# A change to a kernel

A Trainium2 kernel in Tile. Each change is traced through the code before it is run; then its result is given, and at the end why.

## The inputs

From the reference program:

~~~python
D_MODEL = 1024
BATCH = 1
SEQ = 512
DEPTH = 2
SSM_HEAD_DIM = 64
SSM_HEADS = D_MODEL // SSM_HEAD_DIM
SSM_WIDTH = SSM_HEADS * SSM_HEAD_DIM
SSM_GROUPS = 2
SSM_STATE = 128
SSM_CONV = 7
SSM_CHUNK = 128
ATTN_HEAD_DIM = 64
ATTN_HEADS = D_MODEL // ATTN_HEAD_DIM
ATTN_KV_HEADS = ATTN_HEADS // 4
ATTN_WIDTH = ATTN_HEADS * ATTN_HEAD_DIM
KV_WIDTH = ATTN_KV_HEADS * ATTN_HEAD_DIM
WINDOW = 128
ATTN_BLOCK = 128
KEY_SPAN = ATTN_BLOCK + 2 * WINDOW
REL_BUCKETS = 32
REL_MAX_DIST = 128
MIX_WIDTH = SSM_WIDTH + ATTN_WIDTH
D_FF = 256 * ((8 * D_MODEL // 3 + 255) // 256)
FFN_CONV = 3
NORM_EPS = 1e-6
BC_WIDTH = SSM_GROUPS * SSM_STATE
CONV_CH = SSM_WIDTH + 2 * BC_WIDTH
Z_END = SSM_WIDTH
XBC_END = Z_END + CONV_CH
DT_END = XBC_END + 2 * SSM_HEADS
Q_END = DT_END + ATTN_WIDTH
K_END = Q_END + KV_WIDTH
IN_COLS = K_END + KV_WIDTH
kernel_name = "hymba_ssd_swa_convffn_encoder"
_drawn_inputs = setup_inputs
def setup_inputs(seed: int = 0) -> dict:
    key = jax.random.key(seed)
    ks = jax.random.split(key, 20)
    f32 = jnp.float32
    def nrm(k, shape, scale):
        return jax.random.normal(k, shape, f32) * scale
    dt0 = jnp.exp(jax.random.uniform(ks[6], (DEPTH, 2, SSM_HEADS), f32,
                                     math.log(1e-3), math.log(1e-1)))
    return {
        "x": nrm(ks[0], (BATCH, SEQ, D_MODEL), 1.0),
        "rel_bias": nrm(ks[1], (REL_BUCKETS, ATTN_HEADS), 0.5),
        "norm1_w": 1.0 + nrm(ks[2], (DEPTH, D_MODEL), 0.05),
        "w_in": nrm(ks[3], (DEPTH, D_MODEL, IN_COLS), D_MODEL ** -0.5),
        "conv_w": nrm(ks[4], (DEPTH, SSM_CONV, CONV_CH), SSM_CONV ** -0.5),
        "conv_b": nrm(ks[5], (DEPTH, CONV_CH), 0.01),
        "dt_bias": dt0 + jnp.log(-jnp.expm1(-dt0)),
        "a_log": jnp.log(jax.random.uniform(ks[7], (DEPTH, 2, SSM_HEADS), f32, 1.0, 16.0)),
        "d_skip": 1.0 + nrm(ks[8], (DEPTH, SSM_HEADS), 0.1),
        "ssm_norm_w": 1.0 + nrm(ks[9], (DEPTH, SSM_WIDTH), 0.05),
        "attn_sink": nrm(ks[10], (DEPTH, ATTN_HEADS), 0.5),
        "w_out": nrm(ks[11], (DEPTH, MIX_WIDTH, D_MODEL), MIX_WIDTH ** -0.5),
        "norm2_w": 1.0 + nrm(ks[12], (DEPTH, D_MODEL), 0.05),
        "w_up": nrm(ks[13], (DEPTH, D_MODEL, 2 * D_FF), D_MODEL ** -0.5),
        "ffn_conv_w": nrm(ks[14], (DEPTH, FFN_CONV, D_FF), FFN_CONV ** -0.5),
        "ffn_conv_b": nrm(ks[15], (DEPTH, D_FF), 0.01),
        "w_down": nrm(ks[16], (DEPTH, D_FF, D_MODEL), D_FF ** -0.5),
        "final_norm_w": 1.0 + nrm(ks[17], (D_MODEL,), 0.05),
    }
def setup_inputs(seed=0):
    import zlib
    import numpy as np
    out = dict(_drawn_inputs(seed))
    spreads = {}
    factors = {'conv_b': 3.829, 'attn_sink': 8.0, 'ffn_conv_b': 8.0}
    for name, (base, spread) in spreads.items():
        noise = np.random.default_rng([zlib.crc32(name.encode()), seed]).standard_normal(out[name].shape)
        drawn = base * np.exp(spread * noise) if base else spread * noise
        out[name] = __import__('jax').numpy.asarray(drawn.astype(out[name].dtype))
    for name, factor in factors.items():
        out[name] = (out[name] * factor).astype(out[name].dtype)
    return out
~~~

## The kernel

This version passes the check below. Parts that the changes do not touch are left out, as marked.

~~~python
from contextlib import ExitStack
import concourse.bass as bass
import concourse.tile as tile
from concourse import mybir
from concourse._compat import with_exitstack
F32 = mybir.dt.float32
F32R = mybir.dt.float32r
AF = mybir.ActivationFunctionType
ALU = mybir.AluOpType
PSUM = bass.MemoryType.PSUM
DRAM = bass.MemoryType.DRAM
P = 128
L = 512
NT = L // P
D = 1024
KT = D // P
DEPTH = 2
GROUPS = 2
GH = 8
HD = 64
SSM_W = 1024
X0 = 1024
# ... lines 23 to 28 left out
NKV = 4
FF = 2816
FT = FF // P
SPAN = 384
NEG = -1.0e30
EPS = 1e-6
LAG = 2
TAIL = 3
WBUF = 3
RBUF = 3
RATE_A = 1.2
RATE_S = 1.4
# ... lines 41 to 64 left out
):
    nc = tc.nc
    mm, turn128 = nc.tensor.matmul, nc.tensor.transpose
    V, S, G = nc.vector, nc.scalar, nc.gpsimd
    def f(ap):
        return ap.bitcast(F32)
    def pool(name, **kw):
        return tc.tile_pool(name=name, **kw)
# ... lines 73 to 77 left out
    smp = ctx.enter_context(pool("small", bufs=4))
# ... lines 79 to 82 left out
    def nm(s):
        uid[0] += 1
        return f"{s}_{uid[0]}"
    def dense_bank():
        return psd.tile([P, 512], F32, tag="d", name=nm("pd"))
    def small_bank():
        return pss.tile([P, 512], F32, tag="s", name=nm("psm"))
# ... lines 90 to 94 left out
    def take(key):
        idx = order[key]
        with tc.high_priority():
            prep_split(idx + WBUF)
            prep_raw(idx + WBUF + RBUF - 1)
        return splits.pop(key)
    def kcols(w, kt0, nkt, c0, ncol):
        return w[kt0 * P : (kt0 + nkt) * P, c0 : c0 + ncol].rearrange("(k p) c -> p k c", p=P)
    def multi_unit(w, kt0, nkt, cols):
        tot = sum(c[1] for c in cols)
        pieces = []
        off = 0
        for c0, ncol in cols:
            pieces.append((kt0, nkt, c0, ncol, off, tot))
            off += ncol
        return pieces
    def prep_raw(n):
        while pos["raw"] < min(n, len(units)):
            key, (w, pieces) = units[pos["raw"]]
            raw = rawp.tile([P, 1024], F32, tag="raw", name=nm("raw"))
            for kt0, nkt, c0, ncol, off, pitch in pieces:
                dst = raw[:, : nkt * pitch].rearrange("p (k c) -> p k c", k=nkt)
                nc.sync.dma_start(dst[:, :, off : off + ncol], kcols(w, kt0, nkt, c0, ncol))
            raws[key] = raw
            pos["raw"] += 1
    def prep_split(n):
        while pos["split"] < min(n, len(units)):
            prep_raw(pos["split"] + 1)
            key, (w, pieces) = units[pos["split"]]
            used = pieces[0][1] * pieces[0][5]
            raw = raws.pop(key)
            hi = wp.tile([P, 1024], F32R, tag="whi", name=nm("whi"))
            lo = wp.tile([P, 1024], F32R, tag="wlo", name=nm("wlo"))
            S.copy(hi[:, :used], raw[:, :used])
            V.tensor_tensor(lo[:, :used], raw[:, :used], f(hi[:, :used]), ALU.subtract)
            splits[key] = (hi, lo)
            pos["split"] += 1
    def add_unit(key, w, kt0, nkt, cols):
        order[key] = len(units)
        units.append((key, (w, multi_unit(w, kt0, nkt, cols))))
# ... lines 135 to 138 left out
        def pair(name, cols):
            for j in range(2):
                add_unit((i, name, j), wi, 4 * j, 4, cols)
# ... lines 142 to 165 left out
    def tri(name, op, base, cm, step, src):
        t = cp.tile([P, P], F32R, name=name)
        G.affine_select(out=t, in_=src, pattern=[[step, P]], compare_op=op, fill=0.0, base=base, channel_multiplier=cm)
        return t
    x_dram = dp.tile([L, D], F32, name="x_dram")
    def stream_tile():
        return xp.tile([P, D], F32, tag="x4", name=nm("x4"))
    def load_x(src):
        tiles = [stream_tile() for _ in range(NT)]
        for t in range(NT):
            nc.sync.dma_start(tiles[t], src[t * P : (t + 1) * P, :])
        return tiles
    def norm_weight(npool, src):
        wb = npool.tile([P, D], F32, tag="wb", name=nm("wb"), bufs=1 if npool is npool0 else 2)
        nc.sync.dma_start(wb, src.unsqueeze(0).broadcast_to([P, D]))
        return wb
# ... lines 182 to 184 left out
    def load_x0(t):
        for h in range(2):
            hs = slice(512 * h, 512 * h + 512)
            nc.sync.dma_start(x_sb[t][:, hs], x_in[t * P : (t + 1) * P, hs])
# ... lines 189 to 196 left out
    ones = cp.tile([P, P], F32, name="ones")
    G.memset(ones, 1.0)
    warm = cp.tile([P, 1], F32, name="warm")
    S.activation(warm, ones[:, 0:1], AF.Exp)
    ident = cp.tile([P, P], F32, name="ident")
    G.affine_select(out=ident, in_=ones, pattern=[[-1, P]], compare_op=ALU.is_equal, fill=0.0, base=0, channel_multiplier=1)
    mhalf = cp.tile([P, 1], F32, name="mhalf")
    G.memset(mhalf, -0.5)
    def load_toep(g):
        src = table[4 * g : 4 * g + 4].unsqueeze(0).broadcast_to([P, 4, 512])
        nc.gpsimd.dma_start(toep[g].rearrange("h p c -> p h c"), src)
    def setup():
        for dst, row, n, r in ((cprm, crow, 12, DEPTH * 8), (fprm, frow, FT, DEPTH * 4), (nprm, nrow, KT, DEPTH)):
            ps = small_bank()
            pv = ps[:, : n * r].rearrange("p (a b) -> p a b", a=n)
            for j in range(n):
                turn128(pv[:, j, :], row[:, j * P : (j + 1) * P], ident[:r, :r])
            V.tensor_copy(dst, pv)
    def mm3(o, lh, ll, rh, rl, start, stop):
        mm(o, lh, rh, start=start, stop=False)
        mm(o, lh, rl, start=False, stop=False)
        mm(o, ll, rh, start=False, stop=stop)
    def act_tile(dt=F32R):
        return tp.tile([P, 4, L], dt, tag="t8", name=nm("t8"))
    def rstd_of(ss, n, width=1):
        ms = smp.tile([P, width], F32, tag=f"ms{width}", name=nm("ms"))
        G.tensor_scalar(ms, ss, 1.0 / n, EPS, ALU.mult, ALU.add)
        rs = smp.tile([P, width], F32, tag=f"rs{width}", name=nm("rs"))
        G.tensor_tensor(rs, ms, mhalf.broadcast_to([P, width]), ALU.pow)
        return rs
    def norm_token(npool, t, wb, dst):
        xn = npool.tile([P, D], F32, tag="xn", name=nm("xn"), bufs=4)
        ss = smp.tile([P, 2], F32, tag="ss", name=nm("ss"))
        halves = [slice(512 * b, 512 * b + 512) for b in range(2)]
        for b, cs in enumerate(halves):
            sq = xn[:, cs]
            if dst is None and b == 0:
                G.tensor_tensor(sq, x_sb[t][:, cs], wb[:, cs], ALU.mult)
                sq = npool.tile([P, 512], F32, tag="sq", name=nm("sq"), bufs=2)
            S.activation(sq, x_sb[t][:, cs], AF.Square, scale=1.0 / 32.0, accum_out=ss[:, b : b + 1])
        rs = smp.tile([P, 1], F32, tag="rs1", name=nm("rs"))
        G.tensor_scalar(rs, ss[:, 0:1], ss[:, 1:2], EPS, ALU.add, ALU.add)
        G.tensor_tensor(rs, rs, mhalf, ALU.pow)
        for b, cs in enumerate(halves):
            if dst is None:
                if b == 0:
                    S.mul(xn[:, cs], xn[:, cs], rs)
                else:
                    V.scalar_tensor_tensor(xn[:, cs], x_sb[t][:, cs], rs, wb[:, cs], ALU.mult, ALU.mult)
                nc.sync.dma_start(out[t * P : (t + 1) * P, cs], xn[:, cs])
            elif b == 0:
                V.scalar_tensor_tensor(xn[:, cs], x_sb[t][:, cs], rs, wb[:, cs], ALU.mult, ALU.mult)
            else:
                S.mul(xn[:, cs], x_sb[t][:, cs], rs)
                G.tensor_tensor(xn[:, cs], xn[:, cs], wb[:, cs], ALU.mult)
        if dst is None:
            return
        for b in range(2):
            ps = small_bank()
            pv = ps.rearrange("p (k c) -> p k c", k=4)
            for j in range(4):
                kt = 4 * b + j
                turn128(pv[:, j, :], xn[:, kt * P : (kt + 1) * P], ident)
            h, l = dst[b]
            hs, ls = h[:, :, t * P : (t + 1) * P], l[:, :, t * P : (t + 1) * P]
            S.copy(hs, pv)
            V.tensor_tensor(ls, pv, f(hs), ALU.subtract)
    def ws_part(key, j, acts, banks, w=None, sl=slice(0, L)):
        hi, lo = w or take(key + (j,))
        hv = hi.rearrange("p (k c) -> p k c", k=4)
        lv = lo.rearrange("p (k c) -> p k c", k=4)
        ah, al = acts[j]
        for c in range(2):
            cs = slice(c * P, (c + 1) * P)
            for k in range(4):
                mm3(
                    banks[c][:, sl],
                    hv[:, k, cs],
                    lv[:, k, cs],
                    ah[:, k, sl],
                    al[:, k, sl],
                    start=(j == 0 and k == 0),
                    stop=(j == 1 and k == 3),
                )
    def ws_pair(key, acts, parts=1):
        banks = [dense_bank() for _ in range(2)]
        if parts == 1:
            for j in range(2):
                ws_part(key, j, acts, banks)
        else:
            ws = [take(key + (j,)) for j in range(2)]
            n = L // parts
            for p in range(parts):
                for j in range(2):
                    ws_part(key, j, acts, banks, ws[j], slice(p * n, (p + 1) * n))
        return banks
    def bc_last(ap, n):
        return ap.unsqueeze(2).broadcast_to([P, ap.shape[1], n])
    def conv(dst, src, taps, bias, nt):
        half = nt // 2
        S.activation(dst, src, AF.Identity, bias=bias, scale=taps[half])
        for k in range(nt):
            d = k - half
            if d == 0:
                continue
            lo, hi = max(0, -d), min(L, L - d)
            V.scalar_tensor_tensor(dst[:, lo:hi], src[:, lo + d : hi + d], taps[k], dst[:, lo:hi], ALU.mult, ALU.add)
    class Side:
        def __init__(self):
            self.steps = []
            self.credit = 0.0
        def run(self, gen, rate):
            for _ in gen:
                self.credit = min(self.credit + rate, 2.0)
                while self.credit >= 1.0 and self.steps:
                    self.credit -= 1.0
                    self.steps.pop(0)()
        def finish(self):
            while self.steps:
                self.steps.pop(0)()
    hT = [(act_tile(), act_tile()) for _ in range(2)]
    t_le = tri("t_le", ALU.is_ge, 0, -1, 1, ones)
    t_ge = tri("t_ge", ALU.is_ge, 0, 1, -1, ones)
    t_gt = tri("t_gt", ALU.is_gt, 0, 1, -1, ones)
    t_lt = tri("t_lt", ALU.is_gt, 0, -1, 1, ones)
    def bcast(name, src, width):
        t = cp.tile([P, width], F32, name=name)
        nc.scalar.dma_start(t, src.unsqueeze(0).broadcast_to([P, width]))
        return t
    dtb_all = bcast("dtb_all", dt_bias.rearrange("a b c -> (a b c)"), DEPTH * 32)
    alog_all = bcast("alog_all", a_log.rearrange("a b c -> (a b c)"), DEPTH * 32)
    skip_all = bcast("skip_all", d_skip.rearrange("a b -> (a b)"), DEPTH * 16)
    sink_all = bcast("sink_all", attn_sink.rearrange("a b -> (a b)"), DEPTH * 16)
    expa_all = cp.tile([P, DEPTH * 32], F32, name="expa_all")
    S.activation(expa_all, alog_all, AF.Exp)
    cprm = cp.tile([P, 12, DEPTH * 8], F32, name="cprm")
    fprm = cp.tile([P, FT, DEPTH * 4], F32, name="fprm")
    nprm = cp.tile([P, KT, DEPTH], F32, name="nprm")
    table = dp.tile([16, 512], F32, name="table")
    sums = [dp.tile([NT, 32, P], F32, name=f"sums{i}") for i in range(DEPTH)]
    toep = [dp.tile([4, P, 512], F32, name=f"toep{g}") for g in range(NKV)]
    setupx = ctx.enter_context(ExitStack())
    fp0 = setupx.enter_context(pool("setup", bufs=1, reuse_waits="tile", side="right"))
    rb = fp0.tile([32, 32], F32, name="rb")
    oh = fp0.tile([32, 512], F32, name="oh")
    tb = fp0.tile([32, 512], F32, name="tb")
# ... lines 343 to 350 left out
    crow = fp0.tile([DEPTH * 8, 1536], F32, name="crow")
    frow = fp0.tile([DEPTH * 4, FF], F32, name="frow")
    nrow = fp0.tile([DEPTH, SSM_W], F32, name="nrow")
# ... lines 354 to 363 left out
    for i in range(DEPTH):
        side = Side()
        with ExitStack() as mix:
            ep = mix.enter_context(pool(f"mixer_{i}", bufs=1, reuse_waits="tile"))
            def g_ws(key, acts, done):
                banks = [dense_bank() for _ in range(2)]
                for j in range(2):
                    ws_part(key, j, acts, banks)
                    if j == 1:
                        done(banks)
                    yield
            v_sb = ep.tile([P, NT, 256], F32, name=nm("v"))
            run = ep.tile([P, NT, 2, 16], F32, name=nm("run"))
            dts = ep.tile([P, NT, 32], F32, name=nm("dts"))
            ex = ep.tile([P, 6, NT, 16], F32, name=nm("ex"))
            sd = ep.tile([P, 2, NT, 16], F32, name=nm("sd"))
            dtx = ExitStack()
            dtp = dtx.enter_context(pool(f"dt_{i}", bufs=1, reuse_waits="tile"))
            xdt = dtp.tile([P, NT, 32], F32, name=nm("xdt"))
            vw = [take((i, "vdt", j)) for j in range(3)]
            vb = [dense_bank() for _ in range(NT)]
            for t, j in ((t, j) for t in range(NT) for j in range(3)):
                k0, n = ((0, 3), (3, 3), (6, 2))[j]
                hv, lv = (w[:, : n * 288].rearrange("p (k c) -> p k c", k=n) for w in vw[j])
                sl = slice(t * P, (t + 1) * P)
                for k in range(n):
                    kt = k0 + k
                    ah, al = hT[kt // 4]
                    mm3(vb[t][:, :288], ah[:, kt % 4, sl], al[:, kt % 4, sl], hv[:, k], lv[:, k], kt == 0, kt == KT - 1)
                if j == 2:
                    S.copy(v_sb[:, t, :], vb[t][:, :256])
                    V.tensor_tensor(xdt[:, t, :], vb[t][:, 256:288], dtb_all[:, 32 * i : 32 * i + 32], ALU.add)
            def dt_step():
                def et(name, shape, dt=F32):
                    return dtp.tile([P] + shape, dt, name=nm(name))
                sp_e = et("sp_e", [NT, 32])
                sp_w = et("sp_w", [NT, 32])
                sp_w2 = et("sp_w2", [NT, 32])
                sp_a = et("sp_a", [NT, 32])
                V.scalar_tensor_tensor(sp_e, xdt, -1.0, xdt, ALU.mult, ALU.min)
                S.activation(sp_e, sp_e, AF.Exp)
                V.tensor_scalar(sp_w, sp_e, 2.0, None, ALU.add)
                V.reciprocal(sp_w, sp_w)
                V.tensor_tensor(sp_w, sp_w, sp_e, ALU.mult)
                V.tensor_tensor(sp_w2, sp_w, sp_w, ALU.mult)
                V.tensor_scalar(sp_a, sp_w2, 1.0 / 17.0, None, ALU.mult)
                for n in (15, 13, 11, 9, 7, 5, 3):
                    V.scalar_tensor_tensor(sp_a, sp_a, 1.0 / n, sp_w2, ALU.add, ALU.mult)
                V.scalar_tensor_tensor(sp_a, sp_a, 1.0, sp_w, ALU.add, ALU.mult)
                V.tensor_scalar(dts, xdt, 0.0, None, ALU.max)
                V.scalar_tensor_tensor(dts, sp_a, 2.0, dts, ALU.mult, ALU.add)
                adt = sp_e
                V.scalar_tensor_tensor(
                    adt,
                    dts,
                    -1.0,
                    expa_all[:, 32 * i : 32 * i + 32].unsqueeze(1).broadcast_to([P, NT, 32]),
                    ALU.mult,
                    ALU.mult,
                )
                ps = small_bank()
                cum = ps[:, : 6 * 64].rearrange("p (n c h) -> p n c h", n=6, c=NT)
                for n, (m, o) in enumerate(
                    ((f(t_le), 0), (f(t_gt), 0), (f(t_ge), 16), (f(t_lt), 16), (ones, 0), (ones, 16))
                ):
                    mm(cum[:, n], m, adt[:, :, o : o + 16], start=True, stop=True)
                S.activation(ex, cum, AF.Exp)
                for d in range(2):
                    S.copy(run[:, :, d], cum[:, 2 * d])
                psr = small_bank()
                for c in range(NT):
                    turn128(psr[:32, c * P : (c + 1) * P], run[:, c].rearrange("p d h -> p (d h)"), ident)
                runT = dtp.tile([32, NT, P], F32, name=nm("runT"))
                V.tensor_copy(runT, psr[:32].rearrange("p (c l) -> p c l", c=NT))
                nc.gpsimd.dma_start(sums[i].rearrange("c r l -> r c l"), runT)
                V.tensor_tensor(sd[:, 0], ex[:, 1], dts[:, :, 0:16], ALU.mult)
                V.tensor_tensor(sd[:, 1], ex[:, 3], dts[:, :, 16:32], ALU.mult)
            if i == 0:
                setup()
# ... lines 443 to 449 left out
            def k_done(kb):
                for h in range(NKV):
                    r = (h % 2) * HD
                    src = kb[h // 2][r : r + HD, :]
                    for o in (0, HD):
                        S.copy(kst_h[o : o + HD, h], src)
                    for o in (0, HD):
                        V.tensor_tensor(kst_l[o : o + HD, h], src, f(kst_h[r : r + HD, h]), ALU.subtract)
            side.run(g_ws((i, "k"), hT, k_done), 0)
            class Item:
                pass
            def attn_scores(it):
# ... lines 462 to 467 left out
                m4 = smp.tile([P, 4], F32, tag="m4", name=nm("m4"))
                s4 = ap.tile([P, 4, SPAN + 2], F32, tag="s4", name=nm("s4"), bufs=3)
                G.tensor_copy(s4[:, :, w], sink4)
                for h in range(4):
                    ps = small_bank()
                    q = it.qst[h][:, n * P : (n + 1) * P]
                    mm(ps[:, :w], q, kst_h[:, g, it.k0 : it.k0 + w], start=True, stop=False)
                    mm(ps[:, :w], q, kst_l[:, g, it.k0 : it.k0 + w], start=False, stop=True)
                    V.tensor_tensor_reduce(
                        out=s4[:, h, :w],
                        in0=ps[:, :w],
                        in1=it.bias[h // 2][:, h % 2, it.j0 : it.j1],
                        scale=1.0,
                        scalar=sink4[:, h : h + 1],
                        op0=ALU.add,
                        op1=ALU.max,
                        accum_out=m4[:, h : h + 1],
                    )
                nm4 = smp.tile([P, 4], F32, tag="nm4", name=nm("nm4"))
                V.tensor_scalar(nm4, m4, -1.0, None, ALU.mult)
                den = smp.tile([P, 4], F32, tag="den", name=nm("den"))
                for h in range(4):
                    S.activation(
                        s4[:, h, : w + 1], s4[:, h, : w + 1], AF.Exp, bias=nm4[:, h : h + 1], accum_out=den[:, h : h + 1]
                    )
                rd = smp.tile([P, 4], F32, tag="rd", name=nm("rd"))
                V.reciprocal(rd, den)
                for h in range(4):
                    if h % 2:
                        S.mul(s4[:, h, :w], s4[:, h, :w], rd[:, h : h + 1])
                    else:
                        V.tensor_scalar(s4[:, h, :w], s4[:, h, :w], rd[:, h : h + 1], None, ALU.mult)
                it.s4 = s4
            def attn_turn(it):
                it.pts = []
                for b in range(it.w // P):
                    ps = small_bank()
                    for h in range(4):
                        c = ((h % 2) * 2 + h // 2) * P
                        turn128(ps[:, c : c + P], it.s4[:, h, b * P : (b + 1) * P], ident)
                    pt = ap.tile([P, 512], F32, tag="pt", name=nm("pt"), bufs=4)
                    S.copy(pt, ps)
                    it.pts.append(pt)
            def attn_values(it):
                po = small_bank()
                nb = it.w // P
                for b in range(nb):
                    for c in range(2):
                        mm(
                            po[c * HD : (c + 1) * HD, :256],
                            v_sb[:, it.k0 // P + b, it.g * HD : (it.g + 1) * HD],
                            it.pts[b][:, c * 256 : (c + 1) * 256],
                            start=(b == 0),
                            stop=(b == nb - 1),
                        )
                S.copy(it.mix[:, :, it.n * P : (it.n + 1) * P], po[:, :256].rearrange("p (k c) -> p k c", k=2))
            line = []
            def attn_push(it):
                line.append(it)
                k = len(line)
                if k >= LAG + 2 and line[k - LAG - 2]:
                    attn_values(line[k - LAG - 2])
                if k >= LAG + 1 and line[k - LAG - 1]:
                    attn_turn(line[k - LAG - 1])
                if it:
                    attn_scores(it)
            def g_q(g):
                def done(qb):
                    qst = []
                    for h in range(4):
                        q = ap.tile([P, L], F32R, tag="qst", name=nm("q"), bufs=8)
                        r = (h % 2) * HD
                        src = qb[h // 2][r : r + HD, :]
                        S.mul(q[r : r + HD], src, HD ** -0.5)
                        V.scalar_tensor_tensor(
                            q[HD - r : 2 * HD - r], src, HD ** -0.5, f(q[r : r + HD]), ALU.mult, ALU.subtract
                        )
                        qst.append(q)
                    mixA.append(stream_tile().rearrange("p (k c) -> p k c", k=2))
                    items = []
                    for n in range(NT):
                        it = Item()
                        it.g, it.n, it.qst, it.mix = g, n, qst, mixA[g]
                        items.append(it)
                    def first(items=items):
                        bias = []
                        for b in range(2):
                            bt = ap.tile([P, 2, SPAN], F32, tag="bias", name=nm("bias"), bufs=2)
                            src = bass.AP(
                                tensor=toep[g].tensor,
                                offset=toep[g].offset + 2 * b * P * 512 + 127,
                                ap=[[511, P], [P * 512, 2], [1, SPAN]],
                            )
                            nc.gpsimd.dma_start(bt, src)
                            bias.append(bt)
                        if i == 0 and g < NKV - 1:
                            load_toep(g + 1)
                        for it in items:
                            it.bias = bias
                    first()
                    for it in items:
                        side.steps.append(lambda it=it: attn_push(it))
                yield from g_ws((i, f"q{g}"), hT, done)
            turns = []
            def flush():
                while turns:
                    turns.pop(0)()
            def xbc(g, r):
                def stage(banks, cts, dsts):
                    for bank, ct, dst in zip(banks, cts, dsts):
                        prm = cprm[:, ct, 8 * i : 8 * i + 8]
                        conv(dst, bank, [prm[:, k : k + 1] for k in range(7)], prm[:, 7:8], 7)
                    for dst in dsts:
                        S.activation(dst, dst, AF.Silu)
                def bc_done(banks):
                    bT = ep.tile([P, L], F32, tag="xT", name=nm("bT"), bufs=2)
                    cT = ep.tile([P, L], F32, tag="cT", name=nm("cT"), bufs=2)
                    stage(banks, (8 + g, 10 + g), (bT, cT))
                    r.update(bT=bT, cT=cT)
                    turns.append(bc_turn)
                def bc_turn():
                    bT, cT = r["bT"], r["cT"]
                    ps = small_bank()
                    for c in range(NT):
                        turn128(ps[:, c * P : (c + 1) * P], bT[:, c * P : (c + 1) * P], ident)
                    bk = ep.tile([P, L], F32, tag="bk", name=nm("bk"), bufs=2)
                    S.copy(bk, ps)
                    cbf = ep.tile([P, L], F32, tag="cbf", name=nm("cbf"), bufs=2)
                    cbb = ep.tile([P, L], F32, tag="cbb", name=nm("cbb"), bufs=2)
                    ps = small_bank()
                    for c in range(NT):
                        sl = slice(c * P, (c + 1) * P)
                        mm(ps[:, sl], bT[:, sl], cT[:, sl], start=True, stop=True)
                    pv = ps.rearrange("p (c l) -> p c l", c=NT)
                    for dst, m in ((cbf, t_le), (cbb, t_ge)):
                        V.tensor_tensor(
                            dst.rearrange("p (c l) -> p c l", c=NT),
                            pv,
                            f(m).unsqueeze(1).broadcast_to([P, NT, P]),
                            ALU.mult,
                        )
                    r.update(bk=bk, cbf=cbf, cbb=cbb)
                def x_done(b, banks):
                    flush()
                    if b == 0:
                        r["xk"] = act_tile(F32)
                    xk = r["xk"]
                    xTs = [ep.tile([P, L], F32, tag="xT", name=nm("xT"), bufs=2) for _ in range(2)]
                    stage(banks, (4 * g + 2 * b, 4 * g + 2 * b + 1), xTs)
                    for c2, xT in enumerate(xTs):
                        def turn(xT=xT, col=(2 * b + c2) * P):
                            ps = small_bank()
                            for c in range(NT):
                                turn128(ps[:, c * P : (c + 1) * P], xT[:, c * P : (c + 1) * P], ident)
                            S.copy(xk[:, :, col : col + P], ps.rearrange("p (c k) -> p c k", c=NT))
                        turns.append(turn)
                def bc_first(banks):
                    flush()
                    bc_done(banks)
# ... lines 627 to 629 left out
            def g_z(g, r):
                sz = act_tile(F32)
                r["sz"] = sz
                for half in range(2):
                    ws = [take((i, f"z{g}{half}", j)) for j in range(2)]
                    cs = slice(256 * half, 256 * half + 256)
                    for tp in range(2):
                        bank = dense_bank()
                        for t in (2 * tp, 2 * tp + 1):
                            o = bank[:, (t % 2) * 256 : (t % 2) * 256 + 256]
                            sl = slice(t * P, (t + 1) * P)
                            for kt in range(KT):
                                hv, lv = (w.rearrange("p (k c) -> p k c", k=4)[:, kt % 4] for w in ws[kt // 4])
                                ah, al = hT[kt // 4]
                                mm3(o, ah[:, kt % 4, sl], al[:, kt % 4, sl], hv, lv, kt == 0, kt == KT - 1)
                        flush()
                        S.activation(sz[:, 2 * tp : 2 * tp + 2, cs], bank.rearrange("p (t c) -> p t c", t=2), AF.Silu)
                        yield
            mixS = [None, None]
            def ssd_steps(sp, g, r):
                h0 = GH * g
                xk, bk, cT, cbf, cbb = (r[k] for k in ("xk", "bk", "cT", "cbf", "cbb"))
                def s2(tag, bufs):
                    return sp.tile([P, 512], F32, tag=tag, name=nm(tag), bufs=bufs)
                def v3(t):
                    return t.rearrange("p (h c) -> p h c", h=GH)
                def v4(t):
                    return t.rearrange("p (h c) -> p h c", h=4)
                prev = [{}, {}]
                def states(step):
                    for d in range(2):
                        c = step if d == 0 else NT - 1 - step
                        nxt = c + 1 if d == 0 else c - 1
                        xf = s2("xf", 2)
                        V.tensor_tensor(v3(xf), v3(xk[:, c]), bc_last(sd[:, d, c, h0 : h0 + GH], HD), ALU.mult)
                        st = s2("st", 6)
                        if step:
                            G.tensor_tensor(v3(st), v3(prev[d][c]), bc_last(ex[:, 4 + d, c, h0 : h0 + GH], HD), ALU.mult)
                        ps = small_bank()
                        mm(ps, bk[:, c * P : (c + 1) * P], xf, start=True, stop=True)
                        if step:
                            V.tensor_tensor(st, st, ps, ALU.add)
                        else:
                            S.copy(st, ps)
                        prev[d][nxt] = st
                rows, dcb, ems, pys = {}, {}, {}, {}
                def fetch(u):
                    c, hq = u // 2, 2 * g + u % 2
                    rw = sp.tile([P, 2, 4, P], F32, tag="rows", name=nm("rows"), bufs=3)
                    src = bass.AP(
                        tensor=sums[i].tensor,
                        offset=sums[i].offset + (c * 32 + 4 * hq) * P,
                        ap=[[0, P], [16 * P, 2], [1, 4 * P]],
                    )
                    nc.gpsimd.dma_start(rw.rearrange("p d h l -> p d (h l)"), src)
                    rows[u] = rw
                def build(u):
                    c, hh = u // 2, h0 + 4 * (u % 2)
                    dd = s2("dd", 3)
                    cs = slice(c * P, (c + 1) * P)
                    for h in range(4):
                        hs = slice(h * P, (h + 1) * P)
                        S.mul(dd[:, hs], cbf[:, cs], dts[:, c, hh + h : hh + h + 1])
                        V.scalar_tensor_tensor(
                            dd[:, hs], cbb[:, cs], dts[:, c, 16 + hh + h : 17 + hh + h], dd[:, hs], ALU.mult, ALU.add
                        )
                    dcb[u] = dd
                def decay(u):
                    c, hh = u // 2, h0 + 4 * (u % 2)
                    rw = rows.pop(u)
                    V.tensor_tensor(
                        rw, rw, run[:, c, :, hh : hh + 4].unsqueeze(3).broadcast_to([P, 2, 4, P]), ALU.subtract
                    )
                    em = s2("em", 3)
                    V.tensor_tensor(v4(em), rw[:, 0], rw[:, 1], ALU.min)
                    S.activation(em, em, AF.Exp)
                    V.tensor_tensor(em, em, dcb[u], ALU.mult)
                    ems[u] = em
                def inner(u):
                    c, half = u // 2, u % 2
                    if half == 0:
                        pys[c] = small_bank()
                    for h in range(4):
                        hc = (4 * half + h) * HD
                        mm(
                            pys[c][:, hc : hc + HD],
                            ems[u][:, h * P : (h + 1) * P],
                            xk[:, c, hc : hc + HD],
                            start=True,
                            stop=True,
                        )
                ss = smp.tile([P, NT], F32, tag="gss", name=nm("gss"))
                def outer(c):
                    y = s2("y", 2)
                    G.tensor_tensor(v3(y), v3(xk[:, c]), bc_last(skip_all[:, 16 * i + h0 : 16 * i + h0 + GH], HD), ALU.mult)
                    for d in range(2):
                        if c not in prev[d]:
                            continue
                        po = small_bank()
                        mm(po, cT[:, c * P : (c + 1) * P], prev[d][c], start=True, stop=True)
                        yo = s2("yo", 2)
                        V.tensor_tensor(v3(yo), v3(po), bc_last(ex[:, 2 * d, c, h0 : h0 + GH], HD), ALU.mult)
                        G.tensor_tensor(y, y, yo, ALU.add)
                    V.tensor_tensor(y, y, pys[c], ALU.add)
                    sz = r["sz"]
                    V.tensor_tensor(sz[:, c], sz[:, c], y, ALU.mult)
                    S.activation(y, sz[:, c], AF.Square, accum_out=ss[:, c : c + 1])
                def scale():
                    rs = rstd_of(ss, 512, NT)
                    sz = r["sz"]
                    for c in range(NT):
                        S.mul(sz[:, c], sz[:, c], rs[:, c : c + 1])
                    mixS[g] = (act_tile(), act_tile())
                def turn(js):
                    oh_, ol_ = mixS[g]
                    sz = r["sz"]
                    for j in js:
                        wcol = nprm[:, 4 * g + j, i : i + 1]
                        ps = small_bank()
                        for c in range(NT):
                            turn128(ps[:, c * P : (c + 1) * P], sz[:, c, j * P : (j + 1) * P], ident)
                        S.activation(oh_[:, j], ps, AF.Copy, scale=wcol)
                        V.scalar_tensor_tensor(ol_[:, j], ps, wcol, f(oh_[:, j]), ALU.mult, ALU.subtract)
                def step(k):
                    if k + 1 in range(8):
                        fetch(k + 1)
                    if k - 1 in range(NT - 1):
                        states(k - 1)
                    if k - 2 in range(8):
                        inner(k - 2)
                    if k - 1 in range(8):
                        decay(k - 1)
                    c, odd = divmod(k - 2, 2)
                    if odd and c in range(NT):
                        outer(c)
                    if k in range(8):
                        build(k)
                steps = [lambda k=k: step(k) for k in range(-1, 10)]
                steps.append(scale)
                steps += [lambda: turn((0, 1)), lambda: turn((2, 3))]
                return steps
            r0, r1 = {}, {}
            xs0, xs1 = xbc(0, r0), xbc(1, r1)
            dense = [xs0[0], g_q(0), xs0[1], g_q(1), xs0[2], g_q(2), xs1[0], g_q(3), xs1[1], xs1[2]]
            for n, gen in enumerate(dense):
                side.run(gen, RATE_A if n > 1 else 0)
                if n == 7:
                    side.steps += [lambda: attn_push(None)] * (LAG + 1)
            flush()
            side.finish()
# ... lines 780 to 782 left out
            side.steps += ssd_steps(sp, 0, r0)
            side.run(g_z(0, r0), RATE_S)
            side.run(g_z(1, r1), RATE_S)
            mixT = []
            for b in range(2):
                h, l = act_tile(), act_tile()
                for k in range(4):
                    a = mixA[2 * b + k // 2][:, k % 2]
                    S.copy(h[:, k], a)
                    V.tensor_tensor(l[:, k], a, f(h[:, k]), ALU.subtract)
                mixT.append((h, l))
            side.steps += ssd_steps(sp, 1, r1)
            x_sb = load_x(x_in if i == 0 else x_dram)
            def g_out(half):
                banks = [dense_bank() for _ in range(NT)]
                for j in range(6):
# ... lines 799 to 801 left out
                    for t in range(NT):
                        for k in range(2):
                            kt = 2 * j + k
                            ah, al = mixT[kt // 4] if kt < 8 else mixS[0]
                            sl = slice(t * P, (t + 1) * P)
                            mm3(banks[t], ah[:, kt % 4, sl], al[:, kt % 4, sl], hv[:, k], lv[:, k], kt == 0, kt == 11)
                    if j == 5:
                        for t in range(NT):
                            xs = x_sb[t][:, half * 512 : half * 512 + 512]
                            V.tensor_tensor(xs, xs, banks[t], ALU.add)
                    yield
            for half in range(2):
                side.run(g_out(half), RATE_S)
            side.finish()
            spx.close()
        def token_outer(key, nkt, acts, after):
            banks = [(dense_bank(), small_bank()) for _ in range(NT)]
            def part(t, kts, ws):
                sl = slice(t * P, (t + 1) * P)
                for half in range(2):
                    for kt, (hi, lo) in zip(kts, ws):
                        ah, al = acts(kt)
                        cs = slice(512 * half, 512 * half + 512)
                        mm3(banks[t][half], ah[:, sl], al[:, sl], hi[:, cs], lo[:, cs], kt == 0, kt == nkt - 1)
            for kt in range(nkt - TAIL):
                w = take(key + (kt,))
# ... lines 828 to 831 left out
            for t in range(NT):
                part(t, kts, last)
                for half in range(2):
                    xs = x_sb[t][:, half * 512 : half * 512 + 512]
                    V.tensor_tensor(xs, xs, banks[t][half], ALU.add)
                if t:
                    after(t - 1)
            after(NT - 1)
        with ExitStack() as ffn:
# ... lines 841 to 850 left out
            for ft in range(0, FT, 4):
# ... lines 852 to 854 left out
                else:
                    p_sb += [fp.tile([P, L], F32, name=nm("p")) for _ in range(FT - ft)]
            for p in range(FT // 2):
                gb = ws_pair((i, f"g{p}"), h2, 2 if p == 0 else 1)
                sg = []
                for c in range(2):
                    ft = 2 * p + c
                    prm = fprm[:, ft, 4 * i : 4 * i + 4]
                    s = fp.tile([P, L], F32, tag="sg", name=nm("sg"), bufs=4)
# ... lines 864 to 867 left out
                for c in range(2):
                    V.tensor_tensor(p_sb[2 * p + c], sg[c], ub[c], ALU.mult)
            cache = {}
            def p_split(kt):
                if kt not in cache:
                    h = fp.tile([P, L], F32R, tag="ph", name=nm("ph"), bufs=3)
                    l = fp.tile([P, L], F32R, tag="pl", name=nm("pl"), bufs=3)
                    S.copy(h, p_sb[kt])
                    V.tensor_tensor(l, p_sb[kt], f(h), ALU.subtract)
                    cache[kt] = (h, l)
                return cache[kt]
# ... lines 879 to 881 left out
            def after(t):
                norm_token(fp, t, wb, hT)
                if not lastw:
                    nc.sync.dma_start(x_dram[t * P : (t + 1) * P, :], x_sb[t])
            token_outer((i, "dn"), FT, p_split, after)
_INS = [
# ... lines 888 to 890 left out
def _onehot():
    import numpy as np
    starts = (12, 16, 23, 32, 46, 64, 91)
    oh = np.zeros((32, 512), np.float32)
    for m in range(127, 384):
        rel = m - 255
        n = abs(rel)
        b = n if n < 8 else 8 + sum(n >= s for s in starts)
        oh[b + (16 if rel > 0 else 0), m] = 1.0
    return oh
def kernel(**inputs):
# ... lines 902 to 911 left out
    for name, a in given.items():
        arrays[f"in_{name}_dram"] = a
        args.append(nc.dram_tensor(f"in_{name}_dram", a.shape, _mybir.dt.from_np(a.dtype), kind="ExternalInput").ap())
    args.append(nc.dram_tensor("out_0_dram", (L, D), F32, kind="ExternalOutput").ap())
# ... lines 916 to 920 left out
~~~

## The check

Each version is built for the chip and then run in the instruction-level simulator with its race detector on. The run must end, and the outputs must be finite and agree with the reference within bounds. A version can fail by a data race, a semaphore race, a deadlock, NaN or inf, wrong values, a read of memory that it has not written, or a refusal by the build. The simulator fills memory that was never written with NaN and refuses most reads of bytes that still belong to an earlier tile. Tile gives a tile its slot at its first write; tiles of one tag take their slots in the order in which the code first writes them, while other ready work may be reordered; a deadlock over slots is found when the kernel is built. The race detector takes semaphore waits and drains, with what follows from them, as order. Queue order serves between TensorE's matmuls and transposes, except in the row-tile case below; on another engine it does not order a compute instruction's write after an earlier compute instruction's read, whatever the distance. It also counts as data races, when nothing orders them, two engines on one PSUM bank and 32-partition quadrant, reads included; two matmuls from different row tiles of one tiling mode into one bank and quadrant; and two Pool instructions in which different Q7 cores both read or both write the same 16 partitions, the cores being counted from each operand's start partition. A wait on an engine's compute instruction covers its earlier compute instructions. Most reads of SBUF or PSUM bytes last written under another tensor's name are refused, padding included.

## Change 1, to the kernel above

~~~diff
--- before.py
+++ after.py
@@ -319,6 +319,7 @@
     t_ge = tri("t_ge", ALU.is_ge, 0, 1, -1, ones)
     t_gt = tri("t_gt", ALU.is_gt, 0, 1, -1, ones)
     t_lt = tri("t_lt", ALU.is_gt, 0, -1, 1, ones)
+    behind = t_gt.bitcast(mybir.dt.int32)
     def bcast(name, src, width):
         t = cp.tile([P, width], F32, name=name)
         nc.scalar.dma_start(t, src.unsqueeze(0).broadcast_to([P, width]))
@@ -373,12 +374,13 @@
                         done(banks)
                     yield
             v_sb = ep.tile([P, NT, 256], F32, name=nm("v"))
-            run = ep.tile([P, NT, 2, 16], F32, name=nm("run"))
+            own = ep.tile([P, NT, 2, 16], F32, name=nm("own"))
             dts = ep.tile([P, NT, 32], F32, name=nm("dts"))
             ex = ep.tile([P, 6, NT, 16], F32, name=nm("ex"))
             sd = ep.tile([P, 2, NT, 16], F32, name=nm("sd"))
             dtx = ExitStack()
             dtp = dtx.enter_context(pool(f"dt_{i}", bufs=1, reuse_waits="tile"))
+            run = dtp.tile([P, NT, 2, 16], F32, name=nm("run"))
             xdt = dtp.tile([P, NT, 32], F32, name=nm("xdt"))
             vw = [take((i, "vdt", j)) for j in range(3)]
             vb = [dense_bank() for _ in range(NT)]
@@ -428,8 +430,17 @@
                 ):
                     mm(cum[:, n], m, adt[:, :, o : o + 16], start=True, stop=True)
                 S.activation(ex, cum, AF.Exp)
+                V.tensor_scalar(sp_w, dts, 1e-37, None, ALU.max)
+                S.activation(sp_a, sp_w, AF.Ln)
+                S.activation(sp_w2, sp_a, AF.Exp, scale=-1.0)
+                V.tensor_tensor(sp_w, sp_w, sp_w2, ALU.mult)
+                V.scalar_tensor_tensor(sp_a, sp_w, -1.0, sp_a, ALU.add, ALU.add)
                 for d in range(2):
                     S.copy(run[:, :, d], cum[:, 2 * d])
+                V.tensor_tensor(
+                    own.rearrange("p c d h -> p c (d h)"), sp_a, run.rearrange("p c d h -> p c (d h)"), ALU.subtract
+                )
+                V.tensor_tensor(own[:, :, 1], own[:, :, 1], own[:, :, 0], ALU.subtract)
                 psr = small_bank()
                 for c in range(NT):
                     turn128(psr[:32, c * P : (c + 1) * P], run[:, c].rearrange("p d h -> p (d h)"), ident)
@@ -592,21 +603,28 @@
                         turn128(ps[:, c * P : (c + 1) * P], bT[:, c * P : (c + 1) * P], ident)
                     bk = ep.tile([P, L], F32, tag="bk", name=nm("bk"), bufs=2)
                     S.copy(bk, ps)
-                    cbf = ep.tile([P, L], F32, tag="cbf", name=nm("cbf"), bufs=2)
-                    cbb = ep.tile([P, L], F32, tag="cbb", name=nm("cbb"), bufs=2)
+                    cb = ep.tile([P, L], F32, tag="cb", name=nm("cb"), bufs=2)
                     ps = small_bank()
                     for c in range(NT):
                         sl = slice(c * P, (c + 1) * P)
                         mm(ps[:, sl], bT[:, sl], cT[:, sl], start=True, stop=True)
-                    pv = ps.rearrange("p (c l) -> p c l", c=NT)
-                    for dst, m in ((cbf, t_le), (cbb, t_ge)):
-                        V.tensor_tensor(
-                            dst.rearrange("p (c l) -> p c l", c=NT),
-                            pv,
-                            f(m).unsqueeze(1).broadcast_to([P, NT, P]),
-                            ALU.mult,
+                    S.copy(cb, ps)
+                    own_cb = smp.tile([P, NT], F32, tag="own_cb", name=nm("own_cb"))
+                    for c in range(NT):
+                        sl = slice(c * P, (c + 1) * P)
+                        junk = ep.tile([P, P], F32, tag="junk", name=nm("junk"), bufs=2)
+                        V.scalar_tensor_tensor(
+                            junk, ps[:, sl], 1.0, ident, ALU.mult, ALU.mult, accum_out=own_cb[:, c : c + 1]
                         )
-                    r.update(bk=bk, cbf=cbf, cbb=cbb)
+                    skf = ep.tile([P, NT, GH], F32, tag="skf", name=nm("skf"), bufs=2)
+                    V.tensor_tensor(skf, dts[:, :, 16 + GH * g : 16 + GH * g + GH], bc_last(own_cb, GH), ALU.mult)
+                    V.tensor_tensor(
+                        skf,
+                        skf,
+                        skip_all[:, 16 * i + GH * g : 16 * i + GH * g + GH].unsqueeze(1).broadcast_to([P, NT, GH]),
+                        ALU.add,
+                    )
+                    r.update(bk=bk, cb=cb, skf=skf)
                 def x_done(b, banks):
                     flush()
                     if b == 0:
@@ -648,7 +666,7 @@
             mixS = [None, None]
             def ssd_steps(sp, g, r):
                 h0 = GH * g
-                xk, bk, cT, cbf, cbb = (r[k] for k in ("xk", "bk", "cT", "cbf", "cbb"))
+                xk, bk, cT, cb, skf = (r[k] for k in ("xk", "bk", "cT", "cb", "skf"))
                 def s2(tag, bufs):
                     return sp.tile([P, 512], F32, tag=tag, name=nm(tag), bufs=bufs)
                 def v3(t):
@@ -672,7 +690,7 @@
                         else:
                             S.copy(st, ps)
                         prev[d][nxt] = st
-                rows, dcb, ems, pys = {}, {}, {}, {}
+                rows, ems, pys = {}, {}, {}
                 def fetch(u):
                     c, hq = u // 2, 2 * g + u % 2
                     rw = sp.tile([P, 2, 4, P], F32, tag="rows", name=nm("rows"), bufs=3)
@@ -683,27 +701,18 @@
                     )
                     nc.gpsimd.dma_start(rw.rearrange("p d h l -> p d (h l)"), src)
                     rows[u] = rw
-                def build(u):
-                    c, hh = u // 2, h0 + 4 * (u % 2)
-                    dd = s2("dd", 3)
-                    cs = slice(c * P, (c + 1) * P)
-                    for h in range(4):
-                        hs = slice(h * P, (h + 1) * P)
-                        S.mul(dd[:, hs], cbf[:, cs], dts[:, c, hh + h : hh + h + 1])
-                        V.scalar_tensor_tensor(
-                            dd[:, hs], cbb[:, cs], dts[:, c, 16 + hh + h : 17 + hh + h], dd[:, hs], ALU.mult, ALU.add
-                        )
-                    dcb[u] = dd
                 def decay(u):
                     c, hh = u // 2, h0 + 4 * (u % 2)
                     rw = rows.pop(u)
+                    for h in range(4):
+                        S.activation(rw[:, 1, h], rw[:, 1, h], AF.Identity, bias=own[:, c, 1, hh + h : hh + h + 1])
+                    V.copy_predicated(rw[:, 0], behind.unsqueeze(1).broadcast_to([P, 4, P]), rw[:, 1])
+                    for h in range(4):
+                        S.activation(rw[:, 0, h], rw[:, 0, h], AF.Exp, bias=own[:, c, 0, hh + h : hh + h + 1])
+                    em = s2("em", 3)
                     V.tensor_tensor(
-                        rw, rw, run[:, c, :, hh : hh + 4].unsqueeze(3).broadcast_to([P, 2, 4, P]), ALU.subtract
+                        v4(em), rw[:, 0], cb[:, c * P : (c + 1) * P].unsqueeze(1).broadcast_to([P, 4, P]), ALU.mult
                     )
-                    em = s2("em", 3)
-                    V.tensor_tensor(v4(em), rw[:, 0], rw[:, 1], ALU.min)
-                    S.activation(em, em, AF.Exp)
-                    V.tensor_tensor(em, em, dcb[u], ALU.mult)
                     ems[u] = em
                 def inner(u):
                     c, half = u // 2, u % 2
@@ -721,7 +730,7 @@
                 ss = smp.tile([P, NT], F32, tag="gss", name=nm("gss"))
                 def outer(c):
                     y = s2("y", 2)
-                    G.tensor_tensor(v3(y), v3(xk[:, c]), bc_last(skip_all[:, 16 * i + h0 : 16 * i + h0 + GH], HD), ALU.mult)
+                    G.tensor_tensor(v3(y), v3(xk[:, c]), bc_last(skf[:, c], HD), ALU.mult)
                     for d in range(2):
                         if c not in prev[d]:
                             continue
@@ -762,8 +771,6 @@
                     c, odd = divmod(k - 2, 2)
                     if odd and c in range(NT):
                         outer(c)
-                    if k in range(8):
-                        build(k)
                 steps = [lambda k=k: step(k) for k in range(-1, 10)]
                 steps.append(scale)
                 steps += [lambda: turn((0, 1)), lambda: turn((2, 3))]
~~~

### Trace

1. Hunks in order.
- `behind`: an int32 view of the F32R tile `t_gt`, [128,128].
- `run` moves from `ep` to `dtp`; a new `own` [128,4,2,16] fp32 takes its place in `ep`.
- `dt_step`: max, Ln, Exp, mult and a fused add reuse `sp_w`, `sp_a`, `sp_w2`; two subtracts write `own`.
- `bc_turn`: tags `cbf`, `cbb` go. New tags are `cb` (bufs 2), `own_cb` (`smp`, bufs 4), `junk` (bufs 2), `skf` (bufs 2). The second `small_bank` is now read by ScalarE and by VectorE.
- `ssd_steps`: `build`, `dcb` and tag `dd` go. `decay` now has 4 Identity, one `copy_predicated`, 4 Exp and one multiply by `cb`.
- `outer` uses `skf[:, c]` in place of `skip_all`; `step` drops `build(k)`.

2. Masks. The affine value is `cm*p + step*j`. `t_le` gives j-p>=0, so it is 1 for p<=j. `t_ge` is 1 for p>=j. `t_gt` gives p-j>0, so it is 1 for p>j. The matmul is `lhsT.T @ rhs`, so `cum[:,0][l]` = sum over p<=l of adt forward, written F[l]. `cum[:,2][l]` = sum over p>=l of adt backward, written B[l]. `run[:,:,0]`=F and `run[:,:,1]`=B. In `fetch`, offset `(c*32+4*hq)*P` and step `16*P` give `rw[p,d,h,l]` = run[l,c,d,4hq+h], and 4hq equals `hh`.

3. Old value of `em[p,l]`. It was exp(min(F[l]-F[p], B[l]-B[p])) times `dd`, with `dd` = CB·(p<=l)·dtf[p] + CB·(p>=l)·dtb[p]. adt is negative, so for p<l the min picks F[l]-F[p], and for p>l it picks B[l]-B[p]. On the diagonal the value is CB[p,p]·(dtf+dtb).

4. New value. `sp_a` ends as ln(dt) + (dt·exp(-ln dt) - 1), one Newton correction of the log. Layouts agree: `dts` columns 0:16 are forward and 16:32 backward, matching `(d h)`. So own0 = ln dtf - F[p]. After the second subtract, own1 = ln dtb - B[p] - own0.
- p<=l: `behind` is 0 and `rw[:,0]` stays F[l]. Exp with bias own0 gives dtf[p]·exp(F[l]-F[p]).
- p>l: `behind` is nonzero and `rw[:,0]` becomes B[l]+own1. Adding own0 gives B[l]-B[p]+ln dtb, so the result is dtb[p]·exp(B[l]-B[p]).
- p=l: only CB·dtf appears. Is the dtb term lost? `own_cb[p,c]` is the row sum of `ps[:, sl]*ident`, which is CB[p,p]. `skf` = dtb[p,c,GH*g+h]·CB[p,p] + skip, and `outer` multiplies `xk[:, c]` by it with the token on the partition. That restores the term, and `16 + GH*g` matches `16 + hh + h` of the removed `build`.

5. Can Exp overflow now that the min is gone and `cb` is unmasked? Each selected exponent is a non-positive difference plus ln dt, so it is at most ln dt. The unselected B[l]+own1 for p<=l is never exponentiated. `max(dts, 1e-37)` keeps Ln finite. exp(-ln dt) is at most 1e37, below the fp32 maximum. No inf or NaN arises.

6. Precision. |F| over 128 tokens with A up to 16 can reach a few hundred, possibly about 1000. There an fp32 ulp is 3e-5 to 6e-5. The backward path adds and later removes own0, costing two or three further roundings of that size, about 1e-4 relative on some weights at worst. The old F[l]-F[p] already carried the rounding of sums of that size. The Newton step leaves the Exp error, measured in the Trainium skill's page "ScalarE: Activation LUTs" at up to 165 ULP, about 2e-5. The bounds are not printed, so this stays a small open risk of the same order as before.

7. Is `run` read after `dtx` closes? Its remaining readers are the `own` subtract and `turn128(psr..., run[:, c]...)`, both inside `dt_step`, where `dtp` also supplies `runT`. The reader in `decay` was removed. The call of `dt_step` and the close of `dtx` are in lines left out. `own` is written in full, all 4×32 columns, before any `decay`. `sp_w`, `sp_w2` and `sp_a` are dead after `dts` is formed; `adt` aliases `sp_e`, which the new lines leave alone.

8. PSUM readers. `S.copy(cb, ps)` and the four `V.scalar_tensor_tensor(junk, ps[:, sl], ...)` read one bank on all quadrants. The Trainium skill's page "PSUM — Partial Sum Buffer" counts read against read from two engines as a collision. Both accesses go through the single pool tile `ps`, and Tile serializes same-bank pairs of two engines within one tensor, so a semaphore separates them. The `own` subtract reads `run` in SBUF and adds no reader to the `cum` bank. The four matmuls with `start=True, stop=True` write disjoint columns, and a start clears bits and leaves data, so all 512 columns are valid.

9. Slots. `bc_turn` runs once per group, twice per layer. `cb` and `skf` take slot 0 for g=0 and slot 1 for g=1, both live until their `ssd_steps`; two tiles fit two slots, and `ep` is new per layer. `junk` trips c=0,1 take slots 0,1; c=2,3 wait for the release of earlier tiles whose only access is their own write, so no cycle forms. `own_cb` is freed after the first `skf` multiply. For `rows` (bufs 3): step(-1) fetches u=0, step(0) u=1, step(1) fetches u=2 and then decays u=0. step(2) fetches u=3 into the slot of u=0, whose last reader was written in step(1). step(8) decays u=7. `em` keeps its order: written at k-1, read by `inner` one step later. SBUF shrinks, since `dd` (6 KiB) and one 4 KiB tag go, against about 1.8 KiB added.

10. Waits lost with `build`. It ordered `decay` after `dts`, `cbf` and `cbb`. `decay` now reads `own` and `cb` directly, so Tile draws those edges. The chain on `rw` is DMA, ScalarE writes to `rw[:,1,h]`, VectorE read and write, ScalarE writes to `rw[:,0,h]`, VectorE read; each pair overlaps in bytes of one tile and gets a semaphore.

11. Operand legality. The `junk` instruction has one PSUM tensor input and an fp32 accumulator output. GpSimd in `outer` reads `xk` and `skf`, both SBUF from partition 0. The biases are [128,1] fp32 pointers. In `copy_predicated`, destination, mask and source all start at partition 0, and all are [128,4,128] with 4-byte elements. The mask bits are those of 1.0 or zero, written by `tri` under the name `t_gt`, which the bitcast keeps. `copy_predicated` has not appeared in the printed kernel. On its argument order and on a stride-0 mask the Trainium skill does not say; (out, mask, data) is the order the call uses.

12. Weighing. The algebra matches the old value below, on and above the diagonal. No unwritten read, slot cycle or overflow was found. The riskiest new memory access is the VectorE read of `ps[:, sl]` beside `S.copy(cb, ps)`, closed by both using the one tile from `ps = small_bank()`. What stays open is a refusal of `copy_predicated` with the broadcast int32 mask, and after it the rounding of step 6. Neither is shown by the printed lines. The forecast is a pass.

Verdict before the run: it passes the check (chance of passing: 72 in 100).

### Result

The version passed the check. It also gave the right result on a Trainium2 chip.

## Why change 1 passed

A near version produced NaN or inf:

~~~text
NonfiniteError: dt.float32@rows_588_3257_set+128:[[1024, 128], [1, 128]]_acted has 391 nonfinite elements, 2.386474609375%
~~~

From that version to this one:

~~~diff
--- before.py
+++ after.py
@@ -441,4 +441,5 @@
                     own.rearrange("p c d h -> p c (d h)"), sp_a, run.rearrange("p c d h -> p c (d h)"), ALU.subtract
                 )
+                V.tensor_tensor(own[:, :, 1], own[:, :, 1], own[:, :, 0], ALU.subtract)
                 psr = small_bank()
                 for c in range(NT):
@@ -705,9 +706,8 @@
                     rw = rows.pop(u)
                     for h in range(4):
-                        for d in range(2):
-                            S.activation(rw[:, d, h], rw[:, d, h], AF.Exp, bias=own[:, c, d, hh + h : hh + h + 1])
-                    V.copy_predicated(
-                        rw[:, 0], behind.unsqueeze(1).broadcast_to([P, 4, P]), rw[:, 1]
-                    )
+                        S.activation(rw[:, 1, h], rw[:, 1, h], AF.Identity, bias=own[:, c, 1, hh + h : hh + h + 1])
+                    V.copy_predicated(rw[:, 0], behind.unsqueeze(1).broadcast_to([P, 4, P]), rw[:, 1])
+                    for h in range(4):
+                        S.activation(rw[:, 0, h], rw[:, 0, h], AF.Exp, bias=own[:, c, 0, hh + h : hh + h + 1])
                     em = s2("em", 3)
                     V.tensor_tensor(
~~~

The easiest place to break was the exponent in `decay`, because the change removes the `ALU.min` that used to pick the non-positive difference before Exp. With F and B the running sums in `run[:, :, 0]` and `run[:, :, 1]`, `adt` is non-positive, so F[l]-F[p] is positive for p>l and B[l]-B[p] for p<l.

The near version ran `AF.Exp` on `rw[:, d, h]` for both d before `copy_predicated`, so these positive differences were exponentiated too. An fp32 exp overflows above about 88.7. The message names a `rows` tile and the pattern `[[1024, 128], [1, 128]]`: 128 partitions with row pitch 2·4·128 = 1024, 128 elements each, which is one `rw[:, d, h]` slice. 391 of 16384 is 2.386%. The offset `+128` likely means `rw[:, 0, 1]`.

The passing version applies only `AF.Identity` to `rw[:, 1, h]`, selects with `behind`, then runs Exp, so each exponent is a non-positive difference plus ln dt. `V.tensor_tensor(own[:, :, 1], own[:, :, 1], own[:, :, 0], ALU.subtract)` cancels the `own[:, c, 0, ...]` bias that the shared Exp adds to backward entries.

The deciding rule, no NaN or inf on the way, comes from the check and the message. By the code, the select would have overwritten those entries; no chip run of the near version is shown.

The trace in hindsight. Step 5 decided it: each selected exponent is at most ln dt, and the unselected half is never exponentiated, which is what the near version lacked. Step 4 supplied the cancellation and the diagonal term in `skf`.

The build and both runs settle the acceptance and argument order of `copy_predicated` with the broadcast int32 mask, and the rounding doubt of step 6 for these inputs. Step 7 rested on left-out lines, the call of `dt_step` and the close of `dtx`. Step 6 guessed the size of F, and step 11 took the argument order without a skill page.

To carry over. When a change replaces a min or clamp ahead of Exp with a masked select, check that the select comes before the Exp, and work out the sign and size of the exponent on the side that the mask discards.
